# A change to a kernel

A Trainium2 kernel in raw Bass. Each change is traced through the code before it is run; then its result is given, and at the end why.

## The inputs

From the reference program:

~~~python
D_MODEL = 1024
BATCH = 1
SEQ = 1024
DEPTH = 1
N_MEM = 256
MEM_HEADS = 4
MEM_HEAD_DIM = D_MODEL // MEM_HEADS
HEAD_DIM = 64
SWA_HEADS = D_MODEL // HEAD_DIM
SWA_KV_HEADS = 4
WINDOW = 128
BLOCK = 128
REL_BUCKETS = 32
REL_MAX_DIST = 128
CONV_WIDTH = D_MODEL
CONV_K = 3
D_FF = 2816
EPS = 1e-6
NEG_INF = -1e30
POS_PAD = 1 << 30
Q_WIDTH = SWA_HEADS * HEAD_DIM
KV_WIDTH = SWA_KV_HEADS * HEAD_DIM
IN_WIDTHS = (Q_WIDTH, KV_WIDTH, KV_WIDTH, CONV_WIDTH, CONV_WIDTH, CONV_WIDTH, D_MODEL, D_MODEL)
IN_WIDTH = Q_WIDTH + 2 * KV_WIDTH + 3 * CONV_WIDTH + 2 * D_MODEL
kernel_name = "hybrid_gated_swa_shortconv_macaron"
_drawn_inputs = setup_inputs
def setup_inputs(seed: int = 0) -> dict:
    key = jax.random.key(seed)
    ks = jax.random.split(key, 24)
    f32 = jnp.float32
    def dense(k, shape, fan_in):
        return jax.random.normal(k, shape, f32) * (fan_in ** -0.5)
    def gain(k, shape):
        return 1.0 + 0.05 * jax.random.normal(k, shape, f32)
    L = DEPTH
    x = jax.random.normal(ks[0], (BATCH, SEQ, D_MODEL), f32)
    mem = jax.random.normal(ks[1], (BATCH, N_MEM, D_MODEL), f32)
    offsets = jax.random.randint(ks[2], (BATCH, 1), 0, 1024, dtype=jnp.int32)
    positions = offsets + jnp.arange(SEQ, dtype=jnp.int32)[None, :]
    return {
        "x": x,
        "mem": mem,
        "positions": positions,
        "rel_bias": 0.5 * jax.random.normal(ks[3], (REL_BUCKETS, SWA_HEADS), f32),
        "ffn1_norm": gain(ks[4], (L, D_MODEL)),
        "ffn1_w_gu": dense(ks[5], (L, D_MODEL, 2 * D_FF), D_MODEL),
        "ffn1_w_down": dense(ks[6], (L, D_FF, D_MODEL), D_FF),
        "mix_norm": gain(ks[7], (L, D_MODEL)),
        "w_in": dense(ks[8], (L, D_MODEL, IN_WIDTH), D_MODEL),
        "sinks": 0.5 * jax.random.normal(ks[9], (L, SWA_HEADS), f32),
        "conv_w": dense(ks[10], (L, CONV_K, CONV_WIDTH), CONV_K),
        "w_out": dense(ks[11], (L, D_MODEL, D_MODEL), D_MODEL),
        "xattn_norm": gain(ks[12], (L, D_MODEL)),
        "mem_norm": gain(ks[13], (L, D_MODEL)),
        "xattn_wq": dense(ks[14], (L, D_MODEL, D_MODEL), D_MODEL),
        "xattn_wkv": dense(ks[15], (L, D_MODEL, 2 * D_MODEL), D_MODEL),
        "xattn_wo": dense(ks[16], (L, D_MODEL, D_MODEL), D_MODEL),
        "ffn2_norm": gain(ks[17], (L, D_MODEL)),
        "ffn2_w_gu": dense(ks[18], (L, D_MODEL, 2 * D_FF), D_MODEL),
        "ffn2_w_down": dense(ks[19], (L, D_FF, D_MODEL), D_FF),
        "final_norm": gain(ks[20], (D_MODEL,)),
    }
def setup_inputs(seed=0):
    import zlib
    import numpy as np
    out = dict(_drawn_inputs(seed))
    spreads = {}
    factors = {'sinks': 8.0, 'xattn_norm': 8.0, 'mem_norm': 8.0, 'ffn2_norm': 3.254}
    for name, (base, spread) in spreads.items():
        noise = np.random.default_rng([zlib.crc32(name.encode()), seed]).standard_normal(out[name].shape)
        drawn = base * np.exp(spread * noise) if base else spread * noise
        out[name] = __import__('jax').numpy.asarray(drawn.astype(out[name].dtype))
    for name, factor in factors.items():
        out[name] = (out[name] * factor).astype(out[name].dtype)
    return out
~~~

## The kernel

This version passes the check below. Parts that the changes do not touch are left out, as marked.

~~~python
from contextlib import ExitStack
import numpy as np
import concourse.bass as bass
from concourse import mybir
F32, F32R, I32 = mybir.dt.float32, mybir.dt.float32r, mybir.dt.int32
ALU, ACT, AX = mybir.AluOpType, mybir.ActivationFunctionType, mybir.AxisListType
P = 128
D, S, F, M = 1024, 1024, 2816, 256
HALF = 512
DT, FT, NB = D // P, F // P, S // P
HEADS, KVH, HD = 16, 4, 64
MEM_HEADS, MHD = 4, 256
# ... lines 13 to 20 left out
KV_BLOCKS, FFN_BLOCKS, QKV_BLOCKS, CONV_BLOCKS, Q_BLOCKS, O_BLOCKS = 16, 3 * FT, 12, 48, 8, 8
KV0 = 0
FFN1 = KV0 + KV_BLOCKS
QKV0 = FFN1 + FFN_BLOCKS
CONV0 = QKV0 + QKV_BLOCKS
Q0 = CONV0 + CONV_BLOCKS
O0 = Q0 + Q_BLOCKS
FFN2 = O0 + O_BLOCKS
BLOCKS = FFN2 + FFN_BLOCKS
FFN1_D, CONV_D, O_D, FFN2_D = 0, FT, FT + DT, FT + 2 * DT
FFN1_T, CONV_T, FFN2_T = 0, FT, FT + DT
# ... lines 32 to 37 stand in the diff
        return
    eng.wait_ge(sem, n + CREDIT)
def stand(eng, passed):
    eng.sem_inc(passed, 1)
def hs(h):
    return slice(h * HALF, (h + 1) * HALF)
def build(nc, xT, memT, weights, gains, conv_w, table, onehot, sinks, positions, out):
    with ExitStack() as ctx:
        def sb(name, shape, dt=F32):
            return ctx.enter_context(nc.sbuf_tensor(name, shape, dt))
# ... lines 48 to 61 left out
        x, kz, vv, qs, pt = overlay(
# ... lines 63 to 67 left out
        qkv = sb("qkv", [P, QKV_BLOCKS, S])
        wsp = sb("wsp", [P, 2, 2, 1024], F32R)
        raw = sb("raw", [P, 2, 1024])
        rstd = sb("rstd", [P, S])
        sq = sb("sq", [P, 2, HALF])
        memh, act, gate, up, bias, sc, vst, mrg, cu, cv, kx, vx, qx, sx, px = overlay(
# ... lines 74 to 80 stand in the diff
             ("sx", [P, 2, HALF], F32), ("px", [P, 2, 2, 2, 256], F32R)])
        gn = sb("gn", [P, 6, DT])
        cw = sb("cw", [P, DT, 3])
# ... lines 84 to 98 stand in the diff
        negt = qkv[:, 8, 0:P]
        ipos = qkv[0:1, 2, :].bitcast(I32)
        ihalf = qkv[0:1, 3:5, :].bitcast(I32)
        fpos = (qkv[0:1, 6, :], qkv[0:1, 11, :])
        fpad = (qkv[0:1, 8, P:2 * P], qkv[0:1, 8, 2 * P:3 * P])
        fdiff = qkv[0:1, 3:5, 0:S - 1]
        odd = sb("odd", [1, 4])
# ... lines 106 to 109 left out
        vnat = qkv[:, 9:11, :]
        kmem = qkv[:, 8:10, :].rearrange("p a (b m) -> p (a b) m", m=M)
        vmem = qkv[:, 10:12, :]
        cC, cB, cG, cA = (qkv[:, 8 + n, :] for n in range(4))
        acc = x[:, 0:4, :].rearrange("p a (b k) -> p (a b) k", k=2 * P)
        prod = x[:, 4:8, :].rearrange("p a (b k) -> p (a b) k", k=2 * P)
        krow = bias[:, 0, :].rearrange("p (c k) -> p c k", c=2)
# ... lines 117 to 123 stand in the diff
        psB = psum("psB", [P, 2, HALF])
# ... lines 125 to 130 stand in the diff
            return psD[:, 2 + n % 2, :]
        bias_dram = nc.dram_tensor("bias_dram", (NB * REGION,), F32)
        vrow_dram = nc.dram_tensor("vrow_dram", (ROWLEN,), F32)
        kv_dram = nc.dram_tensor("kv_dram", (P, 4, 1024), F32)
# ... lines 135 to 155 left out
        vec_setup = sem("vec_setup")
        vrow_mm, vrow_cp = sem("vrow_mm"), sem("vrow_cp")
        counted = {}
        def csem(name, engine):
            s = sem(name)
            counted.setdefault(engine, []).append(s)
            return s
        w_high = csem("w_high", "pool")
        w_ready = csem("w_ready", "pool")
        half_done = csem("half_done", "pe")
        d_full = csem("d_full", "pe")
        ss_full = csem("ss_full", "pe")
        a_read, b_read = csem("a_read", "dve"), csem("b_read", "dve")
        x_added = csem("x_added", "dve")
        h_high = csem("h_high", "act")
        h_low = csem("h_low", "dve")
        sq_made = csem("sq_made", "act")
        root = csem("root", "act")
        rstd_made = csem("rstd_made", "dve")
        silu_done = csem("silu_done", "act")
# ... lines 176 to 182 stand in the diff
        vv_high, vv_low = csem("vv_high", "act"), csem("vv_low", "dve")
# ... lines 184 to 193 stand in the diff
        pt_high, pt_low = csem("pt_high", "act"), csem("pt_low", "dve")
        pv_done = csem("pv_done", "pe")
        o_out = csem("o_out", "act")
        conv_v = csem("conv_v", "dve")
        conv_s = csem("conv_s", "act")
        xo_high, xo_low = csem("xo_high", "act"), csem("xo_low", "dve")
        act_passed, pool_passed = sem("act_passed"), sem("pool_passed")
# ... lines 201 to 203 left out
        outs = sem("outs")
        kxs, kxl = csem("kxs", "act"), csem("kxl", "dve")
        def credits(eng, name):
            for s in counted[name]:
# ... lines 208 to 213 stand in the diff
            def fetch(n, s):
                sp.dma_start(raw[:, s, :], weights[n, :, :] if isinstance(n, int)
                             else weights[bass.ds(n, 1), :, :].rearrange("a p n -> p (a n)")).then_inc(raw_in[s], 16)
            fetch(0, 0)
            fetch(1, 1)
            with sp.Fori(1, CONV0 // 2 + 1) as i:
# ... lines 220 to 223 left out
            def bias_unit(r, par, j, u):
                need(sp, scored, u - 3)
                dst = bias[:, j % 4, :].rearrange("p (h s k) -> p h s k", h=2, s=2)
                for half in range(2):
                    slot = 1 - par if half == 0 else par
# ... lines 229 to 244 left out
        def _(pool):
            credits(pool, "pool")
            pool.memset(ident[:, :], 0.0).then_inc(setup, 1)
# ... lines 248 to 250 left out
            pool.affine_select(out=ident[:, :], in_=ident[:, :], compare_op=ALU.not_equal, fill=1.0,
                               base=0, pattern=[[-1, P]], channel_multiplier=1).then_inc(setup, 1)
            def split(n, s, i):
                pool.wait_ge(raw_in[s], 16 * (i + 1))
                need(pool, half_done, 2 * n - 2)
                stand(pool, pool_passed)
                pool.tensor_scalar(wsp[:, s, 0, :], raw[:, s, :], 1.0, 0.0, ALU.mult, ALU.add).then_inc(w_high, 1)
# ... lines 258 to 268 stand in the diff
                for s in range(2):
                    split(2 * i + s, s, i)
            THRESHOLDS = STARTS[1:] + [WINDOW]
            HEAD_STEPS = 4 * (BUCKETS + 1)
            BLOCK_STEPS = 8 + 2 * len(THRESHOLDS) + HEAD_STEPS
            def general_bias(b):
                base = 1 + BLOCK_STEPS * b
                n = 0
                def step(ins):
                    nonlocal n
                    n += 1
                    ins.then_inc(gen, 1)
# ... lines 281 to 284 left out
                with nc.allow_non_contiguous_dma(reason="a position per partition"):
                    pool.dma_start(qcol, bass.AP(pos_dram, P + b * P, [[1, P], [POS_ROW, 2]])).then_inc(rows_in, 16)
# ... lines 287 to 299 left out
                with pool.Fori(0, BUCKETS + 1) as r:
                    at = base + n + 4 * r
# ... lines 302 to 304 left out
                    pool.tensor_tensor(prod, one_of.rearrange("p (a k) -> p a k", a=1).to_broadcast([P, HEADS, 2 * P]),
                                       trow[:, bass.ds(r * HEADS, HEADS)].rearrange("p (h a) -> p h a", a=1)
                                       .to_broadcast([P, HEADS, 2 * P]), ALU.mult).then_inc(gen, 1)
                    pool.wait_ge(gen, at + 2)
                    pool.tensor_tensor(acc, acc, prod, ALU.add).then_inc(gen, 1)
                    pool.tensor_scalar(bkt, bkt, -1.0, 0.0, ALU.add, ALU.add).then_inc(gen, 1)
                    pool.wait_ge(gen, at + 4)
# ... lines 312 to 314 left out
                pool.dma_start(region(b, 0, P, P, [[RUN, HEADS], [1, 2 * P]]), acc).then_inc(region_out, 16)
# ... lines 316 to 322 left out
            with pool.If(pool.value_load(flags[0:1, 0:1], min_val=0, max_val=1) > 0):
                pool.memset(trow[:, BUCKETS * HEADS:(BUCKETS + 1) * HEADS], NEG_INF).then_inc(gen, 1)
                pool.dma_start(trow[:, 0:BUCKETS * HEADS], bass.AP(table.tensor, 0, [[0, P], [1, BUCKETS * HEADS]])
                               ).then_inc(rows_in, 16)
                with pool.Fori(0, NB) as b:
                    general_bias(b)
# ... lines 329 to 343 stand in the diff
                for s in range(2):
                    split(2 * i + s, s, i)
        @block.tensor
        def _(pe):
            credits(pe, "pe")
            def three(o, lhs, rhs, start, stop):
                pe.matmul(o, lhs[0], rhs[0], start=start, stop=False)
                pe.matmul(o, lhs[0], rhs[1], start=False, stop=False)
                return pe.matmul(o, lhs[1], rhs[0], start=False, stop=stop)
# ... lines 353 to 355 left out
            def column(n, s, bank, read, use, first=None):
                need(pe, w_ready, n + 1)
                for half in range(2):
                    need(pe, read, 2 * use + half - 1)
                    for k in range(DT):
                        if first is not None:
                            first(half, k)
                        ins = three(bank[:, half, :], wtile(s, k), [h[:, part, k, hs(half)] for part in range(2)],
                                    k == 0, k == DT - 1)
                    ins.then_inc(half_done, 1)
            def rows(n, s, dn, rhs, ready=None):
                need(pe, w_ready, n + 1)
                for r in range(16):
# ... lines 369 to 372 left out
                    ins = three(psD[:, r % 4, :], wtile(s, m), rhs(half), True, True)
# ... lines 374 to 394 left out
            def kv_block(n, s, bank, read, use):
                need(pe, w_ready, n + 1)
                need(pe, read, use)
                for k in range(DT):
                    ins = three(bank[:, 0, 0:M], wtile(s, k), [memh[:, part, k, :] for part in range(2)],
# ... lines 400 to 442 left out
            column(QKV0, 0, psA, a_read, use_a(QKV_A), first=boundary(1))
            need(pe, root, 4)
            column(QKV0 + 1, 1, psB, b_read, use_b(QKV_B))
            with pe.Fori(1, QKV_BLOCKS // 2) as i:
                column(QKV0 + 2 * i, 0, psA, a_read, use_a(QKV_A) + i)
                column(QKV0 + 2 * i + 1, 1, psB, b_read, use_b(QKV_B) + i)
# ... lines 449 to 497 stand in the diff
                return [mrg[:, part, hs(half)] for part in range(2)]
            def mrg_ready(t):
                def wait(half):
# ... lines 501 to 521 left out
            with pe.Fori(1, Q_BLOCKS // 2) as i:
                column(Q0 + 2 * i, 0, psA, a_read, use_a(Q_A) + i)
                column(Q0 + 2 * i + 1, 1, psB, b_read, use_b(Q_B) + i)
            need(pe, a_read, 2 * use_a(FFN2_A))
            need(pe, b_read, 2 * use_b(FFN2_B))
            def xattn_head(hd):
                need(pe, x_added, 16 * (O_D + 2 * hd))
# ... lines 529 to 535 stand in the diff
                            ins = three(psS(v)[:, qb * 256:(qb + 1) * 256],
                                        [qx[:, v % 2, part, kt, qb * P:(qb + 1) * P] for part in range(2)],
                                        [kx[:, part, kt, :] for part in range(2)], kt == 0, kt == 1)
                    ins.then_inc(qk_done, 1)
                def turn(v):
                    u = 64 + 4 * hd + v
                    need(pe, normed, u + 1)
                    need(pe, pt_low, u - 1)
                    for mt in range(2):
                        for qb in range(2):
                            ins = pe.transpose(psT(v)[:, mt * 256 + qb * P:mt * 256 + (qb + 1) * P],
                                               sx[:, v % 2, qb * 256 + mt * P:qb * 256 + (mt + 1) * P], ident[:, :])
                    ins.then_inc(turned, 1)
                def pv(v):
                    u = 64 + 4 * hd + v
                    need(pe, pt_low, u + 1)
                    need(pe, xo_low, 4 * hd + v - 1)
                    for dt in range(2):
                        for mt in range(2):
                            ins = three(psO(v)[:, dt * 256:(dt + 1) * 256],
                                        [vx[:, part, mt, dt * P:(dt + 1) * P] for part in range(2)],
                                        [px[:, v % 2, part, mt, :] for part in range(2)], mt == 0, mt == 1)
                    ins.then_inc(pv_done, 1)
# ... lines 559 to 579 left out
        def _(act_e):
# ... lines 581 to 616 left out
            def tile_out(bi, half, k, gain):
                r = 16 * bi + 8 * half + k
                if gain is not None:
                    e.activation(h[:, 0, k, hs(half)], x[:, k, hs(half)], ACT.Copy,
                                 scale=gn[:, gain, k:k + 1]).then_inc(h_high, 1)
# ... lines 622 to 624 left out
            def roots(bi):
                for half in range(2):
                    need(e, ss_full, 16 * bi + 8 * (half + 1))
                    e.activation(rstd[:, hs(half)], psB[:, half, :], ACT.Sqrt, bias=epst[:, 0:1],
                                 scale=1.0 / D).then_inc(root, 1)
# ... lines 630 to 642 left out
            e.dma_start(kv_dram[:, 0:2, :], qkv[:, 0:2, :]).then_inc(kv_saved, 16)
            e.dma_start(kv_dram[:, 2:4, :], vnat).then_inc(kv_saved, 16)
            e.wait_ge(pos_halves, POS_STEPS)
            for c in range(2):
                e.dma_start(bass.AP(pos_dram, c * POS_ROW, [[P, 1], [1, P]]), fpad[c]).then_inc(pos_saved, 16)
                e.dma_start(bass.AP(pos_dram, c * POS_ROW + P, [[S, 1], [1, S]]), fpos[c]).then_inc(pos_saved, 16)
# ... lines 649 to 651 left out
            def ffn(s0, a0, t0):
                with e.Fori(0, FT) as t:
                    for half in range(2):
                        need(e, a_read, 2 * (a0 - 4 + t) + half + 1)
                        e.activation(gate[:, hs(half)], gate[:, hs(half)], ACT.Silu).then_inc(silu_done, 1)
                    for half in range(2):
                        need(e, act_mid, 2 * (t0 + t) + half + 1)
                        e.activation(act[:, 0, hs(half)], up[:, hs(half)], ACT.Copy).then_inc(act_high, 1)
# ... lines 660 to 664 left out
            e.dma_start(x_dram[:, :, :], x[:, :, :]).then_inc(x_saved, 16)
            e.wait_ge(x_saved, 16)
            need(e, h_low, 32)
# ... lines 668 to 720 stand in the diff
                need(e, conv_v, 12 * t + 2)
                stand(e, act_passed)
                tap = cw[:, bass.ds(t, 1), 0:1].rearrange("p a b -> p (a b)")
                for half in range(2):
                    e.activation(cv[:, hs(half)], cu[:, half * HALF:(half + 1) * HALF], ACT.Copy, scale=tap
                                 ).then_inc(conv_s, 1)
                for half in range(2):
                    need(e, b_read, 2 * (CONV_B - 4 + 2 * t + 1) + half + 1)
                    e.activation(cG[:, hs(half)], cG[:, hs(half)], ACT.Sigmoid).then_inc(conv_s, 1)
                for half in range(2):
                    need(e, a_read, 2 * (CONV_A - 4 + 3 * t + 2) + half + 1)
                    e.activation(cA[:, hs(half)], cA[:, hs(half)], ACT.Sigmoid).then_inc(conv_s, 1)
                for half in range(2):
                    need(e, act_mid, 2 * (CONV_T + t) + half + 1)
                    e.activation(mrg[:, 0, hs(half)], cB[:, hs(half)], ACT.Copy).then_inc(act_high, 1)
# ... lines 736 to 738 left out
            e.dma_start(qkv[:, 8:12, :], kv_dram[:, :, :]).then_inc(kv_back, 16)
# ... lines 740 to 743 left out
            def xattn_head(hd):
# ... lines 745 to 750 left out
                def queries(v):
                    need(e, qk_done, 64 + 4 * hd + v - 1)
                    stand(e, act_passed)
                    e.activation(qx[:, v % 2, 0, :, :], qkv[:, bass.ds(2 * hd, 2), v * 256:(v + 1) * 256], ACT.Copy,
                                 scale=MHD ** -0.5).then_inc(qs_high, 1)
                def exps(v):
                    u = 64 + 4 * hd + v
                    need(e, maxed, u + 1)
                    need(e, turned, u - 1)
                    for qb in range(2):
                        part = sx[:, v % 2, qb * 256:(qb + 1) * 256]
                        ins = e.activation(part, psS(v)[:, qb * 256:(qb + 1) * 256], ACT.Exp,
                                           bias=nmx[:, v, qb:qb + 1], accum_out=rs[:, v, qb:qb + 1])
                    ins.then_inc(exp_done, 1)
                def high(v):
                    u = 64 + 4 * hd + v
                    need(e, turned, u + 1)
                    need(e, pv_done, u - 1)
                    e.activation(px[:, v % 2, 0, :, :].rearrange("p s k -> p (s k)"), psT(v), ACT.Copy
                                 ).then_inc(pt_high, 1)
                def outp(v):
                    need(e, pv_done, 64 + 4 * hd + v + 1)
                    stand(e, act_passed)
                    e.activation(h[:, 0, bass.ds(2 * hd, 2), v * 256:(v + 1) * 256],
                                 psO(v).rearrange("p (d q) -> p d q", d=2), ACT.Copy).then_inc(xo_high, 1)
# ... lines 776 to 791 left out
            for half in range(2):
                for k in range(0, DT, 4):
                    e.wait_ge(outs, 8 * half + k + 4)
                    e.dma_start(out[:, k:k + 4, hs(half)], qkv[:, k:k + 4, hs(half)]).then_inc(out_done, 16)
            e.wait_ge(out_done, 16 * 4)
        @block.vector
        def _(v_e):
            e = v_e
            credits(e, "dve")
            e.memset(tab[BUCKETS:BUCKETS + 1, :], NEG_INF).then_inc(vec_setup, 1)
            e.memset(epst[:, :], EPS).then_inc(vec_setup, 1)
# ... lines 803 to 809 stand in the diff
                                       in1=memh[:, 0, k, :].bitcast(F32), op0=ALU.mult, op1=ALU.subtract
                                       ).then_inc(m_low, 1)
            steps_done = 0
            def step(ins):
                nonlocal steps_done
                steps_done += 1
                ins.then_inc(pos_halves, 1)
                e.wait_ge(pos_halves, steps_done)
            e.wait_ge(pos_in, 16)
            for b in range(NB):
                ins = e.memset(steps[:, b:b + 1], float(b - 1))
# ... lines 821 to 863 left out
            def add(n, dn, r, scale):
# ... lines 865 to 884 left out
            def ffn(n0, s0, t0, dn0):
# ... lines 886 to 892 left out
                def ups(t):
# ... lines 894 to 901 left out
                    for half in range(2):
                        need(e, act_high, 2 * (t0 + t) + half + 1)
                        need(e, act_mid, 2 * (t0 + t) + half + 1)
                        e.tensor_tensor(act[:, 1, hs(half)], up[:, hs(half)], act[:, 0, hs(half)].bitcast(F32),
                                        ALU.subtract).then_inc(act_low, 1)
                gates(0)
                ups(0)
                with e.Fori(1, FT) as t:
                    gates(t)
                    for r in range(16):
                        add(n0 + 3 * t, dn0 + t - 1, r, 0.5)
# ... lines 913 to 927 stand in the diff
            e.wait_ge(x_saved, 16)
            e.wait_ge(tables_done, 1)
            for g in range(2):
# ... lines 931 to 991 stand in the diff
                v = 12 * t
                A, B = a0 + 3 * t, b0 + 2 * t
                n = CONV0 if peeled else CONV0 - 1 + 6 * t
                k = 2 if peeled else 3
                def scaled(dst, bank, read, n):
                    for half in range(2):
                        need(e, half_done, 2 * n + half + 1)
                        e.tensor_tensor(dst[:, hs(half)], bank[:, half, :], rstd[:, hs(half)], ALU.mult
                                        ).then_inc(read, 1)
# ... lines 1001 to 1003 left out
                for half in range(2):
                    need(e, b_read, 2 * B + half + 1)
                    seg = cu[:, 2 + half * HALF:2 + (half + 1) * HALF]
                    e.tensor_tensor(seg, seg, cC[:, hs(half)], ALU.mult).then_inc(conv_v, 1)
# ... lines 1008 to 1033 left out
                for half in range(2):
                    need(e, conv_s, 6 * t + 4 + half + 1)
                    e.tensor_tensor(cA[:, hs(half)], cA[:, hs(half)], att[:, hs(half)], ALU.mult).then_inc(conv_v, 1)
                for half in range(2):
                    need(e, conv_v, v + 10 + half + 1)
                    e.tensor_tensor(cB[:, hs(half)], cB[:, hs(half)], cA[:, hs(half)], ALU.add).then_inc(act_mid, 1)
                for half in range(2):
# ... lines 1041 to 1043 left out
                    e.tensor_tensor(mrg[:, 1, hs(half)], cB[:, hs(half)], mrg[:, 0, hs(half)].bitcast(F32),
                                    ALU.subtract).then_inc(act_low, 1)
# ... lines 1046 to 1053 left out
            def xattn_head(hd, last):
                need(e, kxs, 2 * hd + 1)
                e.tensor_tensor(kx[:, 1, :, :], kmem[:, bass.ds(2 * hd, 2), :], kx[:, 0, :, :].bitcast(F32),
                                ALU.subtract).then_inc(kxl, 1)
                need(e, kxs, 2 * hd + 2)
# ... lines 1059 to 1069 stand in the diff
                    e.tensor_reduce(nmx[:, v, :], psS(v).rearrange("p (h k) -> p h k", h=2), AX.X, ALU.max,
                                    negate=True).then_inc(maxed, 1)
                def invert(v):
                    u = 64 + 4 * hd + v
                    need(e, exp_done, u + 1)
                    e.reciprocal(rden[:, v, :], rs[:, v, :]).then_inc(inverted, 1)
                    e.sem_inc(scored, 1)
                def low_part(v):
                    need(e, pt_high, 64 + 4 * hd + v + 1)
                    e.tensor_tensor(px[:, v % 2, 1, :, :].rearrange("p s k -> p (s k)"), psT(v),
                                    px[:, v % 2, 0, :, :].rearrange("p s k -> p (s k)").bitcast(F32), ALU.subtract
                                    ).then_inc(pt_low, 1)
                def outp(v):
                    need(e, xo_high, 4 * hd + v + 1)
                    dst = h[:, :, bass.ds(2 * hd, 2), v * 256:(v + 1) * 256]
                    e.tensor_tensor(dst[:, 1, :, :], psO(v).rearrange("p (d q) -> p d q", d=2),
                                    dst[:, 0, :, :].bitcast(F32), ALU.subtract).then_inc(xo_low, 1)
# ... lines 1087 to 1113 left out
def launch_arrays(x, mem, positions, rel_bias, ffn1_norm, ffn1_w_gu, ffn1_w_down, mix_norm, w_in, sinks, conv_w,
# ... lines 1115 to 1132 left out
    at = np.cumsum([0, D, KVH * HD, KVH * HD, D, D, D, D, D])
# ... lines 1134 to 1140 left out
        one = slice(t, t + 1)
# ... lines 1142 to 1172 left out
~~~

## The check

Each version is built for the chip and then run in the instruction-level simulator with its race detector on. The run must end, and the outputs must be finite and agree with the reference within bounds. A version can fail by a data race, a semaphore race, a deadlock, NaN or inf, wrong values, a read of memory that it has not written, or a refusal by the build. The simulator fills memory that was never written with NaN and refuses most reads of bytes that still belong to an earlier tile.

## Change 1, to the kernel above

~~~diff
--- before.py
+++ after.py
@@ -32,6 +32,7 @@
 KV_A, FFN1_A, QKV_A, CONV_A, Q_A, FFN2_A = 0, 8, 30, 36, 60, 64
 KV_B, FFN1_B, QKV_B, CONV_B, Q_B, FFN2_B = 0, 8, 30, 36, 52, 56
 CREDIT = 32
+LAG = 4
 POS_STEPS = 18
 def need(eng, sem, n):
     if isinstance(n, int) and n <= 0:
@@ -74,7 +75,7 @@
             [("memh", [P, 2, DT, M], F32R)],
             [("act", [P, 2, S], F32R), ("gate", [P, S], F32), ("up", [P, S], F32)],
             [("bias", [P, 4, HALF], F32),
-             ("sc", [P, 4, HALF], F32),
+             ("sc", [P, 4, 2, 258], F32),
              ("vst", [P, 2, P], F32)],
             [("mrg", [P, 2, S], F32R), ("cu", [P, S + 2], F32), ("cv", [P, S], F32)],
             [("kx", [P, 2, 2, M], F32R), ("vx", [P, 2, 2, MHD], F32R), ("qx", [P, 2, 2, 2, 256], F32R),
@@ -84,15 +85,10 @@
         ident = sb("ident", [P, P])
         ones = sb("ones", [P, P])
         snk = sb("snk", [P, HEADS])
-        nsnk = sb("nsnk", [P, HEADS])
         tab = sb("tab", [BUCKETS + 1, HEADS])
         epst = sb("epst", [P, 1])
         nmx = sb("nmx", [P, 4, 2])
-        nm = sb("nm", [P, 4, 2])
-        sk = sb("sk", [P, 4, 2])
-        esk = sb("esk", [P, 4, 2])
         rs = sb("rs", [P, 4, 2])
-        den = sb("den", [P, 4, 2])
         rden = sb("rden", [P, 4, 2])
         hot = qkv[0:BUCKETS + 1, 6, 0:RUN]
         vrow = qkv[0:HEADS, 7, 0:RUN]
@@ -117,7 +113,7 @@
         rel, hit = bias[:, 1, 0:2 * P], bias[:, 1, 2 * P:4 * P]
         bkt, one_of = bias[:, 2, 0:2 * P], bias[:, 2, 2 * P:4 * P]
         qcol = bias[:, 3, 0:2]
-        trow = sc[:, 0:2, :].rearrange("p a k -> p (a k)")
+        trow = sc[:, 0:2, :, :].rearrange("p a h k -> p (a h k)")
         def square(bi, half, k):
             return sq[:, k % 2, :] if bi == 0 else qkv[:, k, hs(half)]
         psA = psum("psA", [P, 2, HALF])
@@ -125,6 +121,9 @@
         psD = psum("psD", [P, 4, HALF])
         def psS(n):
             return psA[:, n % 4, :] if n % 4 < 2 else psB[:, n % 4 - 2, :]
+        def psQ(n):
+            return psA[:, n % 2, :] if n % 4 != 2 else psB[:, 0, :]
+        psV = psB[:, 1, 0:P]
         def psT(n):
             return psD[:, n % 2, :]
         def psO(n):
@@ -176,7 +175,8 @@
         act_mid = csem("act_mid", "dve")
         act_high = csem("act_high", "act")
         act_low = csem("act_low", "dve")
-        qs_high, qs_low = csem("qs_high", "act"), csem("qs_low", "dve")
+        qs_high, qs_low = csem("qs_high", "act"), csem("qs_low", "pool")
+        xq_low = csem("xq_low", "dve")
         kz_high, kz_low = csem("kz_high", "act"), csem("kz_low", "dve")
         vst_made = csem("vst_made", "act")
         v_turned = csem("v_turned", "pe")
@@ -184,10 +184,8 @@
         qk_done = csem("qk_done", "pe")
         scored = csem("scored", "dve")
         maxed = csem("maxed", "dve")
-        shifted = csem("shifted", "dve")
         sunk = csem("sunk", "dve")
         exp_done = csem("exp_done", "act")
-        summed = csem("summed", "dve")
         inverted = csem("inverted", "dve")
         normed = csem("normed", "pool")
         turned = csem("turned", "pe")
@@ -208,6 +206,23 @@
                 eng.sem_inc(s, CREDIT)
         def region(r, q0, nq, extra, dims):
             return bass.AP(bias_dram, r * REGION + q0 * ROWLEN + extra, [[ROWLEN, nq], *dims])
+        def windows(eng, slot):
+            for t in range(-4, 12):
+                slot(0, t)
+            with eng.Fori(1, NB // 2) as i:
+                for t in range(-4, 12):
+                    slot(i, t)
+            for t in range(12, 12 + 4 + LAG):
+                slot(NB // 2 - 1, t)
+        def unit(i, t):
+            if isinstance(i, int) and not 0 <= 16 * i + t < NB * DT:
+                return None
+            return 16 * i + t, 2 * i + t // 8, t // 8 % 2, t % 8
+        def prepared(i, t, at):
+            if t % 4 != at or t >= 12 or (isinstance(i, int) and 16 * i + t < -4):
+                return None
+            g = t // 4 + 1
+            return 4 * i + g, 2 * i + g // 2, g // 2 % 2, g % 2
         block = ctx.enter_context(nc.Block())
         @block.sync
         def _(sp):
@@ -258,11 +273,10 @@
                 need(pool, w_high, n + 1)
                 pool.tensor_tensor(wsp[:, s, 1, :], raw[:, s, :], wsp[:, s, 0, :].bitcast(F32),
                                    ALU.subtract).then_inc(w_ready, 1)
-            def normalise(t, ring, u):
+            def normalise(parts, ring, u):
                 need(pool, inverted, u + 1)
                 stand(pool, pool_passed)
-                for hh in range(2):
-                    part = t[:, hh * 256:(hh + 1) * 256]
+                for hh, part in enumerate(parts):
                     ins = pool.tensor_scalar(part, part, rden[:, ring, hh:hh + 1], 0.0, ALU.mult, ALU.add)
                 ins.then_inc(normed, 1)
             with pool.Fori(0, CONV0 // 2 + 1) as i:
@@ -329,15 +343,24 @@
                 pool.sem_inc(tables_done, 1)
             with pool.Else():
                 pool.sem_inc(tables_done, 1)
-            with pool.Fori(0, NB) as b:
-                for j in range(8):
-                    normalise(sc[:, j % 4, :], j % 4, 8 * b + j)
+            def swa_slot(i, t):
+                if r := prepared(i, t, 1):
+                    g, b, par, pr = r
+                    blk = bass.ds(b * P, P)
+                    need(pool, qs_high, g + 1)
+                    stand(pool, pool_passed)
+                    pool.tensor_tensor(qs[:, 1, 4 * pr:4 * pr + 4, :], qkv[:, 4 * pr:4 * pr + 4, blk],
+                                       qs[:, 0, 4 * pr:4 * pr + 4, :].bitcast(F32), ALU.subtract).then_inc(qs_low, 1)
+                if r := unit(i, t - 1):
+                    u, b, par, j = r
+                    normalise([sc[:, j % 4, hh, 0:2 * P] for hh in range(2)], j % 4, u)
+            windows(pool, swa_slot)
             with pool.Fori(CONV0 // 2 + 1, O0 // 2 + 1) as i:
                 for s in range(2):
                     split(2 * i + s, s, i)
             with pool.Fori(0, MEM_HEADS) as hd:
                 for v in range(4):
-                    normalise(sx[:, v % 2, :], v, 64 + 4 * hd + v)
+                    normalise([sx[:, v % 2, qb * 256:(qb + 1) * 256] for qb in range(2)], v, 64 + 4 * hd + v)
                 for s in range(2):
                     split(O0 + 2 + 2 * hd + s, s, O0 // 2 + 1 + hd)
             with pool.Fori(FFN2 // 2 + 1, BLOCKS // 2) as i:
@@ -449,49 +472,42 @@
             need(pe, a_read, 2 * use_a(CONV_A))
             need(pe, b_read, 2 * use_b(CONV_B))
             need(pe, x_added, 16 * CONV_D)
-            def swa_block(b, par):
-                need(pe, vst_made, b + 1)
-                need(pe, o_out, 8 * b)
-                for pr in range(2):
-                    ins = pe.transpose(psO(1)[:, pr * P:(pr + 1) * P], vst[:, pr, :], ident[:, :])
-                ins.then_inc(v_turned, 1)
-                need(pe, qs_low, b + 1)
-                need(pe, kz_low, 2 * b + 2)
-                def qk(j):
-                    need(pe, scored, 8 * b + j - 3)
-                    pr = j // 4
-                    three(psS(j), [qs[:, part, j, :] for part in range(2)],
-                          [kz[:, part, pr, :, :, :].rearrange("p g s k -> p (g s k)") for part in range(2)],
+            def swa_slot(i, t):
+                if r := prepared(i, t, 2):
+                    g, b, par, pr = r
+                    need(pe, vst_made, g + 1)
+                    need(pe, vv_low, g)
+                    pe.transpose(psV, vst[:, pr, :], ident[:, :]).then_inc(v_turned, 1)
+                if r := unit(i, t + 1):
+                    u, b, par, j = r
+                    if j % 4 == 0:
+                        need(pe, qs_low, 4 * i + (t + 1) // 4 + 1)
+                        need(pe, kz_low, 8 * i + 2 * ((t + 1) // 4) + 2)
+                    need(pe, scored, u - (1 if j % 2 else 3))
+                    three(psQ(j), [qs[:, part, j, :] for part in range(2)],
+                          [kz[:, part, j // 4, :, :, :].rearrange("p g s k -> p (g s k)") for part in range(2)],
                           True, True).then_inc(qk_done, 1)
-                def turn(j):
-                    need(pe, normed, 8 * b + j + 1)
-                    need(pe, pt_low, 8 * b + j - 1)
-                    for slot in range(2):
-                        for hh in range(2):
-                            ins = pe.transpose(psT(j)[:, slot * 256 + hh * P:slot * 256 + (hh + 1) * P],
-                                               sc[:, j % 4, hh * 256 + slot * P:hh * 256 + (slot + 1) * P], ident[:, :])
-                    ins.then_inc(turned, 1)
-                def pv(j):
-                    need(pe, pt_low, 8 * b + j + 1)
-                    need(pe, vv_low, b + 1)
-                    need(pe, o_out, 8 * b + j - 1)
+                if r := unit(i, t - 3):
+                    u, b, par, j = r
+                    need(pe, pt_low, u + 1)
+                    if j % 4 == 0:
+                        need(pe, vv_low, 4 * i + (t - 3) // 4 + 1)
+                    need(pe, o_out, u - 1)
                     pr = j // 4
                     for slot in range(2):
                         ins = three(psO(j)[:, 0:256], [vv[:, part, slot, pr * P:(pr + 1) * P] for part in range(2)],
                                     [pt[:, j % 2, part, slot, :] for part in range(2)], slot == 0, slot == 1)
                     ins.then_inc(pv_done, 1)
-                qk(0)
-                qk(1)
-                for j in range(10):
-                    if j + 2 < 8:
-                        qk(j + 2)
-                    if 0 <= j - 0 < 8:
-                        turn(j)
-                    if 0 <= j - 1 < 8:
-                        pv(j - 1)
-            with pe.Fori(0, NB // 2) as i:
-                for par in range(2):
-                    swa_block(2 * i + par, par)
+                if r := unit(i, t - 1):
+                    u, b, par, j = r
+                    need(pe, normed, u + 1)
+                    need(pe, pt_low, u - 1)
+                    for slot in range(2):
+                        for hh in range(2):
+                            ins = pe.transpose(psT(j)[:, slot * 256 + hh * P:slot * 256 + (hh + 1) * P],
+                                               sc[:, j % 4, hh, slot * P:(slot + 1) * P], ident[:, :])
+                    ins.then_inc(turned, 1)
+            windows(pe, swa_slot)
             need(pe, scored, 64)
             need(pe, o_out, 64)
             def mrg_rhs(half):
@@ -529,7 +545,7 @@
                 need(pe, kxl, 2 * hd + 2)
                 def qk(v):
                     u = 64 + 4 * hd + v
-                    need(pe, qs_low, NB + 4 * hd + v + 1)
+                    need(pe, xq_low, 4 * hd + v + 1)
                     need(pe, scored, u - 3)
                     for qb in range(2):
                         for kt in range(2):
@@ -668,53 +684,48 @@
             e.wait_ge(tables_done, 1)
             need(e, a_read, 2 * 32)
             need(e, b_read, 2 * 32)
-            def swa_block(b, par):
-                blk = bass.ds(b * P, P)
-                need(e, qk_done, 8 * b)
-                stand(e, act_passed)
-                e.activation(qs[:, 0, :, :], qkv[:, 0:DT, blk], ACT.Copy, scale=HD ** -0.5).then_inc(qs_high, 1)
-                for g in range(2):
-                    e.activation(kz[g * HD:(g + 1) * HD, 0, :, g, par, :], qkv[g * HD:(g + 1) * HD, 8:10, blk],
-                                 ACT.Copy).then_inc(kz_high, 1)
-                need(e, v_turned, b)
-                stand(e, act_passed)
-                e.activation(vst[:, :, :], qkv[:, 10:12, blk], ACT.Copy).then_inc(vst_made, 1)
-                need(e, v_turned, b + 1)
-                need(e, pv_done, 8 * b)
-                e.activation(vv[:, 0, par, :], psO(1)[:, 0:256], ACT.Copy).then_inc(vv_high, 1)
-                def exps(j):
-                    u = 8 * b + j
-                    need(e, sunk, u + 1)
-                    e.activation(esk[:, j % 4, :], sk[:, j % 4, :], ACT.Exp)
+            def swa_slot(i, t):
+                if r := prepared(i, t, 3):
+                    g, b, par, pr = r
+                    need(e, v_turned, g + 1)
+                    need(e, pv_done, 4 * g - 4)
+                    e.activation(vv[:, 0, par, pr * P:(pr + 1) * P], psV, ACT.Copy).then_inc(vv_high, 1)
+                if r := unit(i, t):
+                    u, b, par, j = r
+                    need(e, maxed, u + 1)
                     for hh in range(2):
-                        part = sc[:, j % 4, hh * 256:(hh + 1) * 256]
-                        ins = e.activation(part, part, ACT.Exp, bias=nm[:, j % 4, hh:hh + 1],
+                        part = sc[:, j % 4, hh, 0:2 * P + 1]
+                        ins = e.activation(part, part, ACT.Exp, bias=nmx[:, j % 4, hh:hh + 1],
                                            accum_out=rs[:, j % 4, hh:hh + 1])
                     ins.then_inc(exp_done, 1)
-                def high(j):
-                    u = 8 * b + j
+                if r := prepared(i, t, 0):
+                    g, b, par, pr = r
+                    blk = bass.ds(b * P, P)
+                    need(e, qk_done, 4 * g - 4)
+                    stand(e, act_passed)
+                    e.activation(qs[:, 0, 4 * pr:4 * pr + 4, :], qkv[:, 4 * pr:4 * pr + 4, blk], ACT.Copy
+                                 ).then_inc(qs_high, 1)
+                    for kh in range(2):
+                        own = slice(kh * HD, (kh + 1) * HD)
+                        e.activation(kz[own, 0, pr, kh, par, :], qkv[own, 8 + pr, blk], ACT.Copy).then_inc(kz_high, 1)
+                    need(e, v_turned, g - 1)
+                    stand(e, act_passed)
+                    e.activation(vst[:, pr, :], qkv[:, 10 + pr, blk], ACT.Copy).then_inc(vst_made, 1)
+                if r := unit(i, t - 2):
+                    u, b, par, j = r
                     need(e, turned, u + 1)
                     need(e, pv_done, u - 1)
                     e.activation(pt[:, j % 2, 0, :, :].rearrange("p s k -> p (s k)"), psT(j), ACT.Copy
                                  ).then_inc(pt_high, 1)
-                def outp(j):
-                    u = 8 * b + j
+                if r := unit(i, t - 4):
+                    u, b, par, j = r
                     need(e, pv_done, u + 1)
                     stand(e, act_passed)
                     for hh in range(2):
-                        ins = e.activation(qkv[hh * HD:(hh + 1) * HD, j, blk],
+                        ins = e.activation(qkv[hh * HD:(hh + 1) * HD, j, bass.ds(b * P, P)],
                                            psO(j)[hh * HD:(hh + 1) * HD, hh * P:(hh + 1) * P], ACT.Copy)
                     ins.then_inc(o_out, 1)
-                for j in range(11):
-                    if j < 8:
-                        exps(j)
-                    if 0 <= j - 1 < 8:
-                        high(j - 1)
-                    if 0 <= j - 2 < 8:
-                        outp(j - 2)
-            with e.Fori(0, NB // 2) as i:
-                for par in range(2):
-                    swa_block(2 * i + par, par)
+            windows(e, swa_slot)
             need(e, pv_done, 64)
             e.dma_start(x[:, :, :], x_dram[:, :, :]).then_inc(x_back, 16)
             def conv_tile(t):
@@ -803,7 +814,6 @@
             e.wait_ge(vrow_mm, 1)
             e.tensor_copy(vrow, psD[0:HEADS, 0, 0:RUN]).then_inc(vrow_cp, 1)
             e.wait_ge(const_in, 48)
-            e.tensor_scalar(nsnk[:, :], snk[:, :], -1.0, None, ALU.mult).then_inc(vec_setup, 1)
             for k in range(DT):
                 e.wait_ge(m_high, k + 1)
                 e.scalar_tensor_tensor(out=memh[:, 1, k, :], in0=mem[:, k, :], scalar=gn[:, 4, k:k + 1],
@@ -913,15 +923,21 @@
                     ups(t)
             ffn(FFN1, 0, FFN1_T, FFN1_D)
             boundary(1, QKV0 - 1, FFN1_D + FT - 1, 0.5, 1)
-            def project(i, n0):
+            def project(i, n0, scale=None):
                 for par, (bank, read) in enumerate(((psA, a_read), (psB, b_read))):
                     for half in range(2):
                         need(e, half_done, 2 * (n0 + 2 * i + par) + half + 1)
-                        e.tensor_tensor(qkv[:, bass.ds(2 * i + par, 1), hs(half)].rearrange("p a s -> p (a s)"),
-                                        bank[:, half, :], rstd[:, hs(half)], ALU.mult).then_inc(read, 1)
+                        dst = qkv[:, bass.ds(2 * i + par, 1), hs(half)].rearrange("p a s -> p (a s)")
+                        if scale is None:
+                            e.tensor_tensor(dst, bank[:, half, :], rstd[:, hs(half)], ALU.mult).then_inc(read, 1)
+                        else:
+                            e.scalar_tensor_tensor(out=dst, in0=bank[:, half, :], scalar=scale,
+                                                   in1=rstd[:, hs(half)], op0=ALU.mult, op1=ALU.mult).then_inc(read, 1)
             e.wait_ge(kv_saved, 32)
             e.wait_ge(bias_made, 16 * 6)
-            with e.Fori(0, QKV_BLOCKS // 2) as i:
+            with e.Fori(0, DT // 2) as i:
+                project(i, QKV0, HD ** -0.5)
+            with e.Fori(DT // 2, QKV_BLOCKS // 2) as i:
                 project(i, QKV0)
             need(e, a_read, 2 * 32)
             need(e, b_read, 2 * 32)
@@ -931,61 +947,48 @@
                 e.memset(kz[g * HD:(g + 1) * HD, :, :, 1 - g, :, :].bitcast(F32), 0.0).then_inc(vec_setup, 1)
                 e.memset(kz[g * HD:(g + 1) * HD, :, :, g, 1, :].bitcast(F32), 0.0).then_inc(vec_setup, 1)
             e.memset(vv[:, :, 1, :].bitcast(F32), 0.0).then_inc(vec_setup, 1)
-            e.wait_ge(vec_setup, 8)
-            def swa_block(b, par):
-                blk = bass.ds(b * P, P)
-                need(e, qs_high, b + 1)
-                e.scalar_tensor_tensor(out=qs[:, 1, :, :], in0=qkv[:, 0:DT, blk], scalar=HD ** -0.5,
-                                       in1=qs[:, 0, :, :].bitcast(F32), op0=ALU.mult, op1=ALU.subtract
-                                       ).then_inc(qs_low, 1)
-                for g in range(2):
-                    need(e, kz_high, 2 * b + g + 1)
-                    rows_g = slice(g * HD, (g + 1) * HD)
-                    e.tensor_tensor(kz[rows_g, 1, :, g, par, :], qkv[rows_g, 8:10, blk],
-                                    kz[rows_g, 0, :, g, par, :].bitcast(F32), ALU.subtract).then_inc(kz_low, 1)
-                need(e, vv_high, b + 1)
-                e.tensor_tensor(vv[:, 1, par, :], psO(1)[:, 0:256], vv[:, 0, par, :].bitcast(F32), ALU.subtract
-                                ).then_inc(vv_low, 1)
-                def score(j):
-                    u = 8 * b + j
+            e.wait_ge(vec_setup, 7)
+            def swa_slot(i, t):
+                if r := unit(i, t):
+                    u, b, par, j = r
+                    need(e, turned, u - 3)
+                    e.tensor_copy(sc[:, j % 4, :, 2 * P:2 * P + 1].rearrange("p h a -> p (h a)"), snk[:, 2 * j:2 * j + 2]
+                                  ).then_inc(sunk, 1)
                     need(e, qk_done, u + 1)
                     e.wait_ge(bias_in[j % 4], 32 * (2 * b + j // 4 + 1))
-                    need(e, turned, u - 3)
-                    ring = j % 4
-                    e.tensor_tensor(sc[:, ring, :], psS(j), bias[:, ring, :], ALU.add).then_inc(scored, 1)
+                    e.tensor_tensor(sc[:, j % 4, :, 0:2 * P], psQ(j).rearrange("p (h k) -> p h k", h=2),
+                                    bias[:, j % 4, :].rearrange("p (h k) -> p h k", h=2), ALU.add).then_inc(scored, 1)
+                if r := unit(i, t - 1):
+                    u, b, par, j = r
+                    need(e, exp_done, u + 1)
+                    e.reciprocal(rden[:, j % 4, :], rs[:, j % 4, :]).then_inc(inverted, 1)
+                if r := unit(i, t):
+                    u, b, par, j = r
+                    need(e, sunk, u + 1)
                     need(e, scored, u + 1)
-                    e.tensor_reduce(nmx[:, ring, :], sc[:, ring, :].rearrange("p (h k) -> p h k", h=2), AX.X, ALU.max,
-                                    negate=True).then_inc(maxed, 1)
-                    need(e, maxed, u + 1)
-                    e.tensor_tensor(nm[:, ring, :], nmx[:, ring, :], nsnk[:, 2 * j:2 * j + 2], ALU.min
-                                    ).then_inc(shifted, 1)
-                    need(e, shifted, u + 1)
-                    e.tensor_tensor(sk[:, ring, :], nm[:, ring, :], snk[:, 2 * j:2 * j + 2], ALU.add
-                                    ).then_inc(sunk, 1)
-                def invert(j):
-                    u = 8 * b + j
-                    ring = j % 4
-                    need(e, exp_done, u + 1)
-                    e.tensor_tensor(den[:, ring, :], rs[:, ring, :], esk[:, ring, :], ALU.add).then_inc(summed, 1)
-                    need(e, summed, u + 1)
-                    e.reciprocal(rden[:, ring, :], den[:, ring, :]).then_inc(inverted, 1)
-                def low_part(j):
-                    need(e, pt_high, 8 * b + j + 1)
+                    e.tensor_reduce(nmx[:, j % 4, :], sc[:, j % 4, :, 0:2 * P + 1], AX.X, ALU.max, negate=True
+                                    ).then_inc(maxed, 1)
+                if r := prepared(i, t, 1):
+                    g, b, par, pr = r
+                    for kh in range(2):
+                        own = slice(kh * HD, (kh + 1) * HD)
+                        need(e, kz_high, 2 * g + kh + 1)
+                        e.tensor_tensor(kz[own, 1, pr, kh, par, :], qkv[own, 8 + pr, bass.ds(b * P, P)],
+                                        kz[own, 0, pr, kh, par, :].bitcast(F32), ALU.subtract).then_inc(kz_low, 1)
+                if r := prepared(i, t - 1, 3):
+                    g, b, par, pr = r
+                    need(e, vv_high, g + 1)
+                    e.tensor_tensor(vv[:, 1, par, pr * P:(pr + 1) * P], psV,
+                                    vv[:, 0, par, pr * P:(pr + 1) * P].bitcast(F32), ALU.subtract).then_inc(vv_low, 1)
+                if r := unit(i, t - 3):
+                    u, b, par, j = r
+                    need(e, pt_high, u + 1)
                     e.tensor_tensor(pt[:, j % 2, 1, :, :].rearrange("p s k -> p (s k)"), psT(j),
                                     pt[:, j % 2, 0, :, :].rearrange("p s k -> p (s k)").bitcast(F32), ALU.subtract
                                     ).then_inc(pt_low, 1)
-                for j in range(10):
-                    if j < 8:
-                        score(j)
-                    if 0 <= j - 1 < 8:
-                        invert(j - 1)
-                    if 0 <= j - 2 < 8:
-                        low_part(j - 2)
-            with e.Fori(0, NB // 2) as i:
-                for par in range(2):
-                    swa_block(2 * i + par, par)
+            windows(e, swa_slot)
             e.memset(cu[:, 0:2], 0.0).then_inc(vec_setup, 1)
-            e.wait_ge(vec_setup, 9)
+            e.wait_ge(vec_setup, 8)
             need(e, o_out, 64)
             a0, b0 = CONV_A - 4, CONV_B - 4
             def conv_tile(t, peeled):
@@ -1059,11 +1062,11 @@
                 e.tensor_tensor(vx[:, 1, :, :], vmem[:, :, bass.ds(hd * MHD, MHD)], vx[:, 0, :, :].bitcast(F32),
                                 ALU.subtract).then_inc(kxl, 1)
                 def queries(v):
-                    need(e, qs_high, NB + 4 * hd + v + 1)
+                    need(e, qs_high, 2 * NB + 4 * hd + v + 1)
                     e.scalar_tensor_tensor(out=qx[:, v % 2, 1, :, :],
                                            in0=qkv[:, bass.ds(2 * hd, 2), v * 256:(v + 1) * 256],
                                            scalar=MHD ** -0.5, in1=qx[:, v % 2, 0, :, :].bitcast(F32),
-                                           op0=ALU.mult, op1=ALU.subtract).then_inc(qs_low, 1)
+                                           op0=ALU.mult, op1=ALU.subtract).then_inc(xq_low, 1)
                 def maxes(v):
                     u = 64 + 4 * hd + v
                     need(e, qk_done, u + 1)
~~~

### Trace

1. The hunks in order:
- `LAG = 4` is added.
- `sc` becomes `[P, 4, 2, 258]`.
- `nsnk, nm, sk, esk, den` go, and `trow` follows the new shape.
- `psQ` uses psA 0, psA 1 and psB 0; `psV` is psB 1.
- `qs_low` moves to Pool, `xq_low` is new, `shifted` and `summed` go.
- `windows`, `unit` and `prepared` are new.
- Pool gets `normalise(parts, ...)`, `qs_low` and `windows`.
- The PE, ACT and DVE attention loops become slots.
- Cross attention uses `xq_low` and `2 * NB`.
- `project` takes a scale, and the `vec_setup` counts drop.

2. Space. The overlay group with `sc` holds 8192 + 8256 + 1024 = 17472 bytes per partition. The `kx..px` group holds 4096 + 4096 + 8192 + 4096 + 8192 = 28672, so the overlay does not grow. `trow` is 1032 contiguous floats, a few more than before.

3. Does every unit run exactly once?
- `slot(i, t)` covers i=0 with t=-4..11, i=1..3 with the same t, and i=3 with t=12..19.
- For `unit(i, t + 1)`: 0..12, then 13..28, 29..44, 45..60, then 61..63.
- For `unit(i, t - 4)`: 0..7, then 8..23, 24..39, 40..55, then 56..63.
- At i=1, t=-4, `t - 4 = -8` gives b=2i-1, par=1, j=0, which is unit 8.

All 64 units occur at both extreme shifts.

4. Groups. With at=1, t=-3, 1, 5, 9 gives g=0..3 per i, 16 in all. The shifted `prepared(i, t - 1, 3)` drops t-1=-5 at i=0 through `< -4`. At i=1 it gives 4-1=3 with b=1, par=1, pr=1. The tail slot t=12 gives t-1=11, group 15. Nothing is missed or doubled.

5. Is a bank of `psQ` rewritten while it is still being scored? Units 0..3 use A0, A1, B0, A1. An odd unit follows u-2 in its bank and needs `scored, u - 1`, which counts units 0..u-2. An even unit follows u-4 and needs u-3. In the slots `maxed` reads `sc` only, so `scored` ends the PSUM read.

6. `psV` has its own bank. The PE transpose waits `vst_made, g + 1` and `vv_low, g`. ACT reads after `v_turned, g + 1`, and DVE reads after `vv_high, g + 1`, so no two engines meet in that bank. The Trainium skill's PSUM page makes even two reads by different engines collide; here the reads are ordered.

7. Operand reuse by group.
- `qs[pr]`, `kz[pr, par]` and `vv[par, pr]` were last read by group g-2, whose last unit is 4g-5.
- `need(e, qk_done, 4 * g - 4)` and `need(e, pv_done, 4 * g - 4)` cover exactly that.
- `vst[pr]` was read by the transpose of g-2, and `need(e, v_turned, g - 1)` covers it.
- Pool's `qs_low` follows `qs_high, g + 1`, and the score matmul at t+1=4 waits `qs_low` 4i+2, which is g+1 for g=4i+1.
- `kz_low` at 8i+2·1+2 = 2g+2 agrees, with two increments per group.
- At unit 60, i=3 and t+1=12, so the need is 16 for `qs_low` and 32 for `kz_low`.

8. Could an attention output overwrite queries that Pool has not read? `outp` writes `qkv[..., j, ...]` after `pv_done, u + 1`. That follows the score of u, which follows `qs_low` of its group. It is ordered.

9. The ring of `sc`, `nmx`, `rs`, `rden`. The sink copy waits `turned, u - 3`, so unit u-4 is transposed. That transposition followed `normed`, `inverted` and `exp_done`, so the exponential's write, the reciprocal and Pool's read of `rden` are all past. The maximum waits both `sunk, u + 1` and `scored, u + 1`, so the same-engine read after write has its waits. Column 256 is written before it is read in every round; column 257 is never read in the slots.

10. Values. The maximum over 257 columns includes the sink, and `accum_out` adds exp(sink - max), the old `den`. Pool normalises columns 0..255 only, and PE transposes 0..255. Query blocks 0..7 are scaled in `project` for i=0..3 by 1/8, and 8..11 are plain. The ACT copy drops the scale, and Pool subtracts from the scaled `qkv`. This is the same arithmetic.

11. Operands. The scaled `project` reads one PSUM and one SBUF tensor, within VectorE's single PSUM input. Pool's subtraction is SBUF only. The `kz_low` inputs share a start partition. The rearrange of `sc[:, j % 4, :, 2 * P:2 * P + 1]` merges a step-258 dim with a size-1 dim. It describes two elements at step 258, and the printed lines do not show how the builder treats that merge.

12. Can the slots wait in a circle? Take slot t.
- PE: qk(t+1) needs the score of t-1 at the latest; pv(t-3) needs low(t-3), DVE slot t; turn(t-1) needs Pool slot t.
- DVE: score(t) needs qk(t) from PE slot t-1; invert(t-1) needs exps(t-1) from ACT slot t-1; low(t-3) needs high(t-3) from ACT slot t-1.
- ACT: exps(t) needs max(t) of DVE slot t; high(t-2) and outp(t-4) need PE slot t-1.
- Pool: normalise(t-1) needs invert(t-1), DVE slot t.

Within one slot the edges run DVE to ACT, DVE to Pool and then to PE; all others go back a slot. No cycle forms.

13. Preparation chain for group 1: ACT slot 0 makes qs, kz and vst; Pool and DVE slot 1 make the low parts; PE slot 2 turns; ACT slot 3 copies and needs `pv_done` 0; DVE slot 4 makes `vv_low`. qk(4) is at slot 3 and pv(4) at slot 7. For middle group 7, ACT at slot 27 needs `pv_done` 24, and unit 23 ran at PE slot 26.

14. `psT` and `psO`: turn waits `pt_low, u - 1`, so u-2 has been read; pv waits `o_out, u - 1`, the same bank's u-2. `pt` is rewritten after `pv_done, u - 1`.

15. Counts. `vec_setup`: tab, epst, four kz memsets and vv make 7, then cu makes 8. Other waits on it, if any, sit in omitted lines. `qs_high` ends at 16 = `2 * NB`, and `xq_low` starts from zero with its own credit. The PE, DVE and ACT uses of cross attention that are printed all agree.

16. Exit. `e.memset(cu[:, 0:2])` reuses the start of `sc`. DVE has passed low(63), which follows `turned` 64, so `sc` is finished with. ACT loads `x` back after `pv_done, 64`, when qs, kz, vv and pt are no longer read. PE waits `scored, 64` and `o_out, 64` before the convolution banks.

17. Zeroed halves. ACT writes `kz` par 1 first for group 2, after `qk_done` 4; that follows `kz_low`, issued after `e.wait_ge(vec_setup, 7)`. `vv` par 1 waits `pv_done` 4 likewise.

18. No fault was found. The riskiest new access is `psV` shared by PE, ACT and DVE, closed by `need(pe, vv_low, g)`. The remaining doubt is the size-1 merge and the omitted waits. A pass is expected.

Verdict before the run: it passes the check (chance of passing: 87 in 100).

### Result

The version passed the check.

## Why change 1 passed

A near version failed with a data race:

~~~text
RaceCondition: Serialization hazard (Pool instruction with Q7 core 4 reading SBUF partitions 64-79 then Pool instruction with Q7 core 0 reading SBUF partitions 64-79): the earlier instruction is Pool instruction #250 and engine Pool is only synchronized with Pool instructions through #248 when the current instruction issues; two Q7 cores both reading, or both writing, the same 16 SBUF partitions at the same time can corrupt data and hang the Pool engine (seen on trn2 hardware). Make the Pool engine wait for the earlier instruction's completion before it issues the current one.
Earlier instruction:
[cut]
~~~

From that version to this one (the hunks that bear on the fault; 2 others are left out):

~~~diff
--- before.py
+++ after.py
@@ -352,11 +352,4 @@
                     pool.tensor_tensor(qs[:, 1, 4 * pr:4 * pr + 4, :], qkv[:, 4 * pr:4 * pr + 4, blk],
                                        qs[:, 0, 4 * pr:4 * pr + 4, :].bitcast(F32), ALU.subtract).then_inc(qs_low, 1)
-                    need(pool, kz_high, 2 * g + 2)
-                    stand(pool, pool_passed)
-                    for kh in range(2):
-                        own = slice(kh * HD, (kh + 1) * HD)
-                        ins = pool.tensor_tensor(kz[own, 1, pr, kh, par, :], qkv[own, 8 + pr, blk],
-                                                 kz[own, 0, pr, kh, par, :].bitcast(F32), ALU.subtract)
-                    ins.then_inc(kz_low, 1)
                 if r := unit(i, t - 1):
                     u, b, par, j = r
@@ -976,4 +969,11 @@
                     e.tensor_reduce(nmx[:, j % 4, :], sc[:, j % 4, :, 0:2 * P + 1], AX.X, ALU.max, negate=True
                                     ).then_inc(maxed, 1)
+                if r := prepared(i, t, 1):
+                    g, b, par, pr = r
+                    for kh in range(2):
+                        own = slice(kh * HD, (kh + 1) * HD)
+                        need(e, kz_high, 2 * g + kh + 1)
+                        e.tensor_tensor(kz[own, 1, pr, kh, par, :], qkv[own, 8 + pr, bass.ds(b * P, P)],
+                                        kz[own, 0, pr, kh, par, :].bitcast(F32), ALU.subtract).then_inc(kz_low, 1)
                 if r := prepared(i, t - 1, 3):
                     g, b, par, pr = r
~~~

The easiest place to break is Pool's queue inside `swa_slot`. The Trainium skill's GPSIMD page says consecutive Pool instructions are no barrier between the Q7 cores. The message adds that two cores reading, or both writing, the same 16 partitions at once is a hazard, and cores count from the operand's start partition.

This version issues only the `qs_low` subtraction and `normalise` there. Both take all 128 partitions from start 0, so each core always serves the same 16 partitions and no extra wait is needed against this hazard.

The near version also issued `pool.tensor_tensor(kz[own, 1, pr, kh, par, :], ...)` on Pool. For `kh` = 1, `own` starts at partition 64, so core 0 reads 64-79, which core 4 reads in a full-width instruction. `need(pool, kz_high, 2 * g + 2)` waits for ACT and `stand` waits for nothing, so Pool's earlier work stayed open. That matches #250 against synchronization through #248. The earlier instruction is likely the `qs_low` subtraction; the message does not name it.

Moving the subtraction to DVE leaves no half-height instruction in this Pool loop. DVE has no Q7 cores, and each subtraction's inputs start on the same partition, as the vector page asks. The simulator's pass settles nothing about the chip.

The trace in hindsight. The forecast was right. Steps 3 to 7 and 12 to 14 decided it: units, groups, bank reuse and slot edges recount as stated. The trace missed the risk that the near run shows: step 11 checks Pool only for "SBUF only" and never asks which Q7 core serves which partitions. Its remark that "The kz_low inputs share a start partition" closes the DVE side. The pass settles step 11's doubt about the size-1 merge. Step 15 left other `vec_setup` waits to omitted lines; steps 2 and 16 rest on an overlay whose body is left out.

To carry over. When work moves onto Pool, compare each operand's start partition with those of the earlier Pool instructions that are still open: where both read or both write, a start at 64 after a full-height one puts two Q7 cores on the same partitions unless a wait or an explicit drain on Pool covers the earlier instruction.
